# A change to a kernel

A Trainium2 kernel in raw Bass. Each change is traced through the code before it is run; then its result is given, and at the end why.

## The inputs

From the reference program:

~~~python
D_MODEL = 1024
BATCH = 1
SEQ = 1024
DEPTH = 1
CHUNK = 64
RNN_WIDTH = 1024
RNN_HEADS = 8
RNN_HEAD_DIM = RNN_WIDTH // RNN_HEADS
CONV_WIDTH = 4
LRU_C = 8.0
SGU_WIDTH = 1024
SGU_GROUPS = 8
SGU_GROUP_DIM = SGU_WIDTH // SGU_GROUPS
SGU_BLOCK = 2 * CHUNK
D_FF = 3 * D_MODEL
FFN_CONV_WIDTH = 3
N_BRANCHES = 2
N_MOD = 6
EPS = 1e-6
IN_COLS = 2 * RNN_WIDTH + 2 * SGU_WIDTH + N_BRANCHES * D_MODEL
kernel_name = "hybrid_rglru_sgu_convffn_block"
_drawn_inputs = setup_inputs
def setup_inputs(seed: int = 0) -> dict:
    key = jax.random.key(seed)
    ks = jax.random.split(key, 26)
    def nrm(k, shape, scale):
        return jax.random.normal(k, shape, jnp.float32) * scale
    a_c = jax.random.uniform(ks[12], (DEPTH, RNN_WIDTH), jnp.float32, 0.9, 0.999)
    s = a_c ** (1.0 / LRU_C)
    lru_lambda = jnp.log(s) - jnp.log1p(-s)
    return {
        "x": nrm(ks[0], (BATCH, SEQ, D_MODEL), 1.0),
        "c": nrm(ks[1], (BATCH, D_MODEL), 1.0),
        "w_ada": nrm(ks[2], (DEPTH, D_MODEL, N_MOD * D_MODEL), D_MODEL ** -0.5),
        "b_ada": nrm(ks[3], (DEPTH, N_MOD * D_MODEL), 0.02),
        "norm_mix_g": 1.0 + nrm(ks[4], (DEPTH, D_MODEL), 0.05),
        "w_in": nrm(ks[5], (DEPTH, D_MODEL, IN_COLS), D_MODEL ** -0.5),
        "rnn_conv_w": nrm(ks[6], (DEPTH, CONV_WIDTH, RNN_WIDTH), CONV_WIDTH ** -0.5),
        "rnn_conv_b": nrm(ks[7], (DEPTH, RNN_WIDTH), 0.02),
        "lru_w_a": nrm(ks[8], (DEPTH, RNN_HEADS, RNN_HEAD_DIM, RNN_HEAD_DIM), RNN_HEAD_DIM ** -0.5),
        "lru_b_a": nrm(ks[9], (DEPTH, RNN_WIDTH), 0.02),
        "lru_w_x": nrm(ks[10], (DEPTH, RNN_HEADS, RNN_HEAD_DIM, RNN_HEAD_DIM), RNN_HEAD_DIM ** -0.5),
        "lru_b_x": nrm(ks[11], (DEPTH, RNN_WIDTH), 0.02),
        "lru_lambda": lru_lambda,
        "sgu_ln_g": 1.0 + nrm(ks[13], (DEPTH, SGU_WIDTH), 0.05),
        "sgu_ln_b": nrm(ks[14], (DEPTH, SGU_WIDTH), 0.02),
        "sgu_w_s": nrm(ks[15], (DEPTH, SGU_GROUPS, SGU_BLOCK, SGU_BLOCK), SGU_BLOCK ** -0.5),
        "sgu_b_s": 1.0 + nrm(ks[16], (DEPTH, SGU_GROUPS, SGU_BLOCK), 0.1),
        "w_branch_a": nrm(ks[17], (DEPTH, RNN_WIDTH, D_MODEL), RNN_WIDTH ** -0.5),
        "w_branch_b": nrm(ks[18], (DEPTH, SGU_WIDTH, D_MODEL), SGU_WIDTH ** -0.5),
        "w_out": nrm(ks[19], (DEPTH, D_MODEL, D_MODEL), D_MODEL ** -0.5),
        "norm_ffn_g": 1.0 + nrm(ks[20], (DEPTH, D_MODEL), 0.05),
        "w_up": nrm(ks[21], (DEPTH, D_MODEL, 2 * D_FF), D_MODEL ** -0.5),
        "ffn_conv_w": nrm(ks[22], (DEPTH, FFN_CONV_WIDTH, 2 * D_FF), FFN_CONV_WIDTH ** -0.5),
        "ffn_conv_b": nrm(ks[23], (DEPTH, 2 * D_FF), 0.02),
        "w_down": nrm(ks[24], (DEPTH, D_FF, D_MODEL), D_FF ** -0.5),
        "norm_final_g": 1.0 + nrm(ks[25], (D_MODEL,), 0.05),
    }
def setup_inputs(seed=0):
    import zlib
    import numpy as np
    out = dict(_drawn_inputs(seed))
    spreads = {}
    factors = {'lru_b_a': 38.301,
     'lru_b_x': 8.0,
     'sgu_ln_g': 6.996,
     'sgu_ln_b': 28.588,
     'ffn_conv_b': 6.072,
     'rnn_conv_b': 3.577,
     'sgu_b_s': 3.564,
     'norm_ffn_g': 2.725}
    for name, (base, spread) in spreads.items():
        noise = np.random.default_rng([zlib.crc32(name.encode()), seed]).standard_normal(out[name].shape)
        drawn = base * np.exp(spread * noise) if base else spread * noise
        out[name] = __import__('jax').numpy.asarray(drawn.astype(out[name].dtype))
    for name, factor in factors.items():
        out[name] = (out[name] * factor).astype(out[name].dtype)
    return out
~~~

## The kernel

This version passes the check below. Parts that the changes do not touch are left out, as marked.

~~~python
from contextlib import ExitStack
import concourse.bass as bass
from concourse import mybir
F32 = mybir.dt.float32
F32R = mybir.dt.float32r
ALU = mybir.AluOpType
ACT = mybir.ActivationFunctionType
AX = mybir.AxisListType.X
P = 128
HALF = 512
EPS = 1e-6
LRU_C = 8.0
def build(nc, a, out):
    _, S, D = a["x"].shape
    KT = D // P
    NB = S // P
# ... lines 17 to 20 left out
    CW = a["rnn_conv_w"].shape[1]
    FW = a["ffn_conv_w"].shape[1]
    ROWS = [
# ... lines 24 to 31 left out
    for t, rows in enumerate(ROWS):
        at = 0
# ... lines 34 to 47 left out
    w_in, w_ada, w_up, w_down = (tiles_of(x) for x in ("w_in", "w_ada", "w_up", "w_down"))
# ... lines 49 to 54 left out
    with ExitStack() as ctx:
        def sem(name):
            return ctx.enter_context(nc.semaphore(name))
        BASE = (nc.sbuf_base + 31) // 32 * 32
        KB = 1024
        TILE = 4 * S
        OFF = {}
        at = BASE
# ... lines 63 to 68 left out
        def place(name, shape, dt, region, offset=0):
            return nc.alloc_sbuf_tensor_at(name, [P] + shape, dt, offset=OFF[region] + offset)
        QUAD = 8 * HALF * 4
        KH = KT // 2
        HALF_OP = KH * P * 4
        def quad(name, region, offset):
            return place(name, [2, KH, HALF], F32R, region, offset)
        yq = place("yq", [4, 2, KH, HALF], F32R, "Y")
        b11, b21, b22, b12 = (yq[:, i, :, :, :] for i in range(4))
        t1q, t2q, t3q = (quad(n, "H", i * QUAD) for i, n in enumerate(("t1q", "t2q", "t3q")))
        t4q = quad("t4q", "Y", 3 * QUAD)
        t1w, t2w, t3w = (place(n, [KH, HALF], F32, "H", i * QUAD + QUAD // 2) for i, n in enumerate(("t1w", "t2w", "t3w")))
        raw = [place(f"raw{i}", [KH, P], F32, r, o) for i, (r, o) in enumerate(
            [("WRAW", i * HALF_OP) for i in range(4)] + [("T", 0), ("T", HALF_OP)])]
        wop = [place(f"wop{i}", [2, KH, P], F32R, "WSP", 2 * i * HALF_OP) for i in range(4)]
        snap_p1 = place("snap_p1", [HALF], F32, "T", 3 * TILE)
        snap_p5 = place("snap_p5", [HALF], F32, "T", 3 * TILE + 4 * HALF)
        snap_u2 = place("snap_u2", [HALF], F32, "BD")
        snap_u2r = place("snap_u2r", [HALF], F32, "T", 2 * TILE)
        xtok = place("xtok", [NB, D], F32, "Y")
        ada_w = [place(f"ada_w{i}", [KT, HALF], F32, r, o * QUAD) for i, (r, o) in enumerate(
            [("H", 0), ("Y", 3), ("H", 1), ("Y", 2)])]
        x0T = place("x0T", [KT, S], F32, "H", 2 * QUAD)
        tn = place("tn", [KT, S], F32, "X")
# ... lines 93 to 102 stand in the diff
        th, m2 = (place(n, [S], F32, "X", (6 + i) * TILE) for i, n in enumerate(("th", "m2")))
        la_a = place("la_a", [S], F32, "H", 3 * QUAD)
        ti = [place(f"ti{i}", [S], F32, "H", 3 * QUAD + (1 + i) * TILE) for i in range(2)]
        bd_raw = place("bd_raw", [2, P], F32, "BD")
        bd_split = place("bd_split", [2, 2, P], F32R, "BD", 2 * P * 4)
        vv = place("vv", [KT, S], F32, "X")
        tg = [place(f"tg{i}", [S], F32, "T", (1 + i) * TILE) for i in range(2)]
        ws_raw = place("ws_raw", [G, P], F32, "T", 1 * TILE)
        vstage = place("vstage", [G, P], F32, "H", 3 * QUAD)
        sbias = place("sbias", [G, P], F32, "H", 3 * QUAD + TILE)
        vhat = place("vhat", [G, P], F32, "H", 3 * QUAD + 2 * TILE)
# ... lines 114 to 155 left out
        ident = const("ident", [P])
        ones = const("ones", [P])
        mod = const("mod", [6 * KT])
        s1 = const("s1", [KT])
        s2 = const("s2", [KT])
        g1h = const("g1h", [KT])
        cact = const("cact", [KT])
# ... lines 163 to 166 left out
        lt = const("lt", [6, KT])
        rs = const("rs", [KT])
# ... lines 169 to 171 left out
        ss = const("ss", [KT])
        eps_t = const("eps_t", [1])
        rsd = const("rsd", [1])
        dsh1 = const("dsh1", [KH])
        dsh = const("dsh", [KH])
        assert coff[0] <= 4 * KB + 512, coff[0]
        def C(name, i=0, n=1):
            c0 = col[name] + i
# ... lines 180 to 186 stand in the diff
            return t[:, :, :].rearrange("p h t -> p (h t)")
        def blocks(t):
            return t[:, :, :].rearrange("p h (b t) -> p (h b) t", t=P)
        consts_made, eps_made, param_T, param_col = sem("consts_made"), sem("eps_made"), sem("param_T"), sem("param_col")
        x_landed = [sem(f"x_landed{i}") for i in range(4)]
        rows_landed = [sem(f"rows_landed{i}") for i in range(2)]
        ada_landed = [[sem(f"ada_landed{p}_{i}") for i in range(2)] for p in range(4)]
# ... lines 194 to 201 stand in the diff
        raw_land = [sem(f"raw_land{i}") for i in range(6)]
        s_made, snapped, joined = sem("s_made"), sem("snapped"), sem("joined")
        bd_landed, bd_hi, bd_lo, bd_done = (sem(x) for x in ("bd_landed", "bd_hi", "bd_lo", "bd_done"))
        tap0, conv_done, xc_hi, xc_lo = (sem(x) for x in ("tap0", "conv_done", "xc_hi", "xc_lo"))
        gelu_done, gates_read, ach, th_ready, w1_ready = (sem(x) for x in ("gelu_done", "gates_read", "scalar_step", "th_ready", "w1_ready"))
        m2_ready, msq_ready, tail_step, scanned, y_ready = (sem(x) for x in ("m2_ready", "msq_ready", "tail_step", "scanned", "y_ready"))
        ya_spilled = [sem(f"ya_spilled{i}") for i in range(2)]
        tg_ready, tg_spilled, tg_back = sem("tg_ready"), [sem(f"tg_spilled{i}") for i in range(2)], [sem(f"tg_back{i}") for i in range(2)]
        zv_ready, ws_landed, ws_masked, ws_psum, ws_ready = (sem(x) for x in ("zv_ready", "ws_landed", "ws_masked", "ws_psum", "ws_ready"))
        r_psum, sbias_ready = sem("r_psum"), sem("sbias_ready")
        staged, v_psum, var_ready, sd_ready, vhat_ready, mix_psum, mixed_ready, zu_ready, yb_ready = (
            sem(x) for x in ("staged", "v_psum", "var_ready", "sd_ready", "vhat_ready", "mix_psum", "mixed_ready",
                             "zu_ready", "yb_ready"))
        kept_back, ya_hi, ya_lo = [sem(f"kept_back{i}") for i in range(2)], sem("ya_hi"), sem("ya_lo")
        yb_hi, yb_lo, ma_done, mb_done, mg_hi, mg_lo = (
            sem(x) for x in ("yb_hi", "yb_lo", "ma_done", "mb_done", "mg_hi", "mg_lo"))
        ring_landed, ring_used = [sem(f"ring_landed{s}") for s in range(2)], sem("ring_used")
        ada_sum, ada_psum, mod_ready = (
            sem(x) for x in ("ada_sum", "ada_psum", "mod_ready"))
        x2_ready, sq2_ready, q2_added = (sem(x) for x in ("x2_ready", "sq2_ready", "q2_added"))
        x2_half, sq2_half, q2_half = sem("x2_half"), sem("sq2_half"), sem("q2_half")
        half_done = sem("half_done")
        ss_ready, ss_root, diag_ready, rbc_ready, nt_ready = (
            sem(x) for x in ("ss_ready", "ss_root", "diag_ready", "rbc_ready", "nt_ready"))
        dsh_ready, t_made = sem("dsh_ready"), sem("t_made")
        tap0ab, taps_done = sem("tap0ab"), sem("taps_done")
        ga_ready, g_ready, hid_hi, hid_lo = (sem(x) for x in ("ga_ready", "g_ready", "hid_hi", "hid_lo"))
        part_raw, part_hi, part_lo = sem("part_raw"), sem("part_hi"), sem("part_lo")
        part_out = [sem(f"part_{n}_out") for n in ("b", "t", "3")]
        block_landed = [sem(f"block_landed{i}") for i in range(7)]
        tile_done, down_used, fin_ready, sqf_ready, qf_added = (
            sem(x) for x in ("tile_done", "down_used", "fin_ready", "sqf_ready", "qf_added"))
        o_psum, o_act, o_dve, stored = (sem(x) for x in ("o_psum", "o_act", "o_dve", "stored"))
        H = [slice(h * HALF, (h + 1) * HALF) for h in range(2)]
        HB = NB // 2
# ... lines 237 to 335 left out
        def _(sp):
            def cols(w, c):
                return w[:, :, c:c + P]
            def load_rows(t):
                for name, n in ROWS[t]:
                    c0 = col[name] - t * P
                    sp.dma_start(prow[c0:c0 + n, t, :], row_src[name]).then_inc(rows_landed[min(t, 1)], 16)
            def load_x(i):
                sp.dma_start(xtok[:, 2 * i:2 * i + 2, :], x_tok[:, 2 * i:2 * i + 2, :]).then_inc(x_landed[i], 16)
            def load_modulation(p):
# ... lines 346 to 351 stand in the diff
                    if freed_by is not None:
                        sp.wait_ge(f_lo, freed_by + 1)
                    if kind in "ML":
                        i = int(name[1])
                        src = w_down[:, 2 * NP + (2 if kind == "L" else 0) + i % 2, i // 2 * HALF:(i // 2 + 1) * HALF]
                        dst = raw[slot][:, :, :].rearrange("p k c -> p (k c)")
                    elif kind == "D":
# ... lines 359 to 361 left out
                    else:
                        row, half = int(name[1]) - 1, int(name[2]) - 1
                        w, c0 = {"R": (w_in, row * D + u * P), "ZU": (w_in, 2 * D + (2 * u + row) * P),
# ... lines 365 to 386 left out
            def ada_pieces(e, start, stop):
                ring = ada_ring[e // 2]
                for k in range(start, stop):
# ... lines 390 to 397 left out
                    sp.dma_start(ring[k % 2][:, :], w_ada[:, k, (e + 2) * D:(e + 3) * D]).then_inc(ring_landed[k % 2], 16)
            load_x(0)
            load_x(1)
            load_rows(0)
            load_x(2)
# ... lines 403 to 411 stand in the diff
            weights(1)
            for e in range(2):
                sp.wait_ge(xT_copied[e], COPIER.count(e))
            sp.dma_start(x_keep[:, :, :], x0T[:, :, :]).then_inc(spilled, 16)
            load_block_diag(0)
            for pos in range(2, NF):
# ... lines 418 to 451 left out
                if SEQ[now] == ("ZU", 1):
                    sp.wait_ge(mixed_ready, NB)
# ... lines 454 to 466 left out
            def part_to_dram(j, part):
                sp.wait_ge(*lo_made(j, part))
# ... lines 469 to 524 left out
        def _(pool):
# ... lines 526 to 530 left out
            def weight_sums(item, parts=(0, 1)):
                n0, at = first_op[item], s_slots[item]
                made = 4 * block_unit[item]
                a11, a21, a22, a12, s1 = (raw[at[x][0]][:, 0:depth[n0], :] for x in ("A11", "A21", "A22", "A12", "S1"))
# ... lines 535 to 543 left out
                if 1 in parts:
# ... lines 545 to 548 left out
                    pool.wait_ge(at["A12"][1], at["A12"][2])
                    pool.wait_ge(s_made, made + 3)
                    nc.gpsimd.tensor_tensor(s1, a12, a11, ALU.subtract).then_inc(s_made, 1)
# ... lines 552 to 564 left out
            for i in range(2 * KT - 1):
# ... lines 566 to 570 left out
                else:
                    pool.wait_ge(qf_added, i)
                    nc.gpsimd.tensor_tensor(qf[:, H[h]], qf[:, H[h]], sqf[i % 4][:, :], ALU.add).then_inc(qf_added, 1)
        @block.tensor
        def _(pe):
            PRODUCTS = ((0, 0), (0, 1), (1, 0))
            def token_sums(psum, h, q=q):
                for j in range(HB):
                    last = nc.tensor.matmul(psum[:, j:j + 1], q[:, h * HALF + j * P:h * HALF + (j + 1) * P],
                                            ones[:, 0:1], start=True, stop=True)
                last.then_inc(ss_ready, 1)
# ... lines 582 to 592 left out
            for i in range(NB):
                pe.wait_ge(x_landed[i // 2], 16)
                if i >= 3:
                    e = COPIER[i - 3]
                    pe.wait_ge(xT_copied[e], COPIER[:i - 2].count(e))
                for m in range(KT):
                    last = nc.tensor.transpose(blocks(ps[XSLOT[i % 3]])[:, m, :], xtok[:, i, m * P:(m + 1) * P], ident[:, :])
                last.then_inc(xT_psum, 1)
                if i == 3:
                    pe.wait_ge(rows_landed[0], 16 * len(ROWS[0]))
                    param_columns(0).then_inc(param_T, 1)
            pe.wait_ge(rows_landed[1], 16 * sum(len(r) for r in ROWS[1:]))
            for t in range(1, len(ROWS)):
                last = param_columns(t)
            last.then_inc(param_T, 1)
            pe.wait_ge(cact_ready, 1)
            def column_sums(acc, n, psum):
# ... lines 610 to 654 stand in the diff
                if pos < 2:
                    return
                pe.wait_ge(*outputs_read(pos - 2, tile))
                now = pos - 1
                m, b, e = prev_unit(now, "R"), V_BLOCK[now] if now in V_BLOCK else None, SUMS_AT[now] if now in SUMS_AT else None
                if m is not None:
                    pe.wait_ge(gates_read, 2 * m + 1 + tile)
                if b is not None:
# ... lines 663 to 742 left out
            def first_gates():
                def gate_tile(s, ks, halves=(0, 1)):
                    for k in ks:
                        pe.wait_ge(norm_lo, k + 1)
                        n = 4 * (k // KH) + s
                        ready(n)
                        for w, x in PRODUCTS:
                            for h in halves:
# ... lines 751 to 767 stand in the diff
                        gate_tile(s, (k,))
                for s in range(4):
                    gate_tile(s, (KT - 2, KT - 1)).then_inc(used, 1)
            def block_diag(m, banks):
                pe.wait_ge(xc_lo, m + 1)
                pe.wait_ge(bd_lo, m + 1)
                pe.wait_ge(gelu_done, m + 1)
                for j in range(2):
                    for w, x in PRODUCTS:
                        for h in range(2):
                            last = nc.tensor.matmul(banks[j][:, h, :], bd_split[:, w, j, :], xc_split[:, x, H[h]],
                                                    start=(w == 0 and x == 0), stop=(w == 1))
                    last.then_inc(bd_done, 1)
            def between(pos, w):
# ... lines 782 to 785 left out
                if SEQ[pos] == ("ZV", 1) and w == 2:
                    pe.wait_ge(*outputs_read(pos - 1, 0))
                    pe.wait_ge(ws_masked, 1)
                    for g in range(G):
                        last = nc.tensor.transpose(blocks(past[0])[:, g, :], ws_raw[:, g, :], ident[:, :])
                    last.then_inc(ws_psum, 1)
                if SEQ[pos] == ("ZV", 2) and w == 2:
                    pe.wait_ge(*outputs_read(pos - 1, 0))
                    pe.wait_ge(ws_ready, 1)
                    for h in range(2):
                        last = nc.tensor.matmul(past[0][:, h, :], ones[:, :],
                                                wsT[:, 4 * h:4 * h + 4, :].rearrange("p g t -> p (g t)"), start=True, stop=True)
                    last.then_inc(r_psum, 1)
                if pos in V_BLOCK:
                    b = V_BLOCK[pos]
                    if w == 1:
                        pe.wait_ge(*outputs_read(pos - 1, 0))
                        pe.wait_ge(staged, b + 1)
                        for g in range(G):
                            last = nc.tensor.transpose(blocks(past[0])[:, g, :], vstage[:, g, :], ident[:, :])
                        last.then_inc(v_psum, 1)
                    if w == 4:
# ... lines 808 to 810 left out
                        for g in range(G):
                            last = nc.tensor.matmul(blocks(past[1])[:, g, :], vhat[:, g, :], wsT[:, g, :], start=True, stop=True)
                        last.then_inc(mix_psum, 1)
# ... lines 814 to 816 left out
            def branch_free(pos):
                def free(s):
                    set_free(pos, s)
                    if s == 1 and pos in SUMS_AT:
# ... lines 821 to 823 left out
                        column_sums(ada_acc[e // 2], KT, BANKS[(pos - 1) % 2][0][:, 0, 0:KT]).then_inc(ada_psum, 1)
# ... lines 825 to 953 left out
            def out_block(i):
# ... lines 955 to 965 left out
                for m in range(KT):
                    if i % HB == 0:
                        pe.wait_ge(fin_ready, KT * (i // HB) + m + 1)
                    last = nc.tensor.transpose(blocks(psum)[:, m, :], fin[:, m, i * P:(i + 1) * P], ident[:, :])
                last.then_inc(o_psum, 1)
# ... lines 971 to 988 left out
        def _(act):
            epsc = eps_t[:, 0:1]
            def hi(n):
                slot, landed, count = slot_of[n]
                act.wait_ge(landed, count)
                if n >= 4:
                    act.wait_ge(*used_at[n - 4])
                nc.scalar.activation(wop[n % 4][:, 0, 0:depth[n], :], raw[slot][:, 0:depth[n], :], ACT.Copy).then_inc(f_hi, 1)
            def snap(pos, i):
# ... lines 998 to 1003 left out
                    act.wait_ge(joined, base - (0, 1, 2)[i])
                elif i == 2:
                    act.wait_ge(tg_spilled[1], 16)
                nc.scalar.activation(dst[:, :], src, ACT.Copy).then_inc(snapped, 1)
            def param_copy(t):
# ... lines 1009 to 1014 stand in the diff
                    if i:
                        act.wait_ge(x_squared, i)
                    nc.scalar.activation(sq0[:, :], xtok[:, i, :], ACT.Square, accum_out=ss[:, i:i + 1])\
                        .then_inc(x_squared, 1)
                for i in (2 * c, 2 * c + 1):
                    if COPIER[i] == 0:
                        act.wait_ge(xT_psum, i + 1)
                        nc.scalar.activation(x0T[:, :, i * P:(i + 1) * P], blocks(ps[XSLOT[i % 3]]), ACT.Copy)\
                            .then_inc(xT_copied[0], 1)
                if c == 1:
                    act.wait_ge(param_T, 1)
# ... lines 1026 to 1045 stand in the diff
                                     tn[:, k, :].rearrange("p (h t) -> p h t", t=HALF), ACT.Identity,
                                     bias=mod[:, k:k + 1]).then_inc(norm_hi, 1)
            u_of = ((t1q, t1w[:, :, :], 1), (t2q, t2w[:, :, :], 2), (t3q, tn[:, 0:KH, H[1]], 4), (t4q, tn[:, KH:KT, H[0]], 3))
            def u_high(i):
                dst, src, made = u_of[i]
                act.wait_ge(u_made, made)
                if i == 2:
                    act.wait_ge(dsh_ready, 1)
                    act.wait_ge(spilled, 16)
                if i == 3:
                    act.wait_ge(*used_at[3])
                if i in (0, 3):
                    nc.scalar.activation(dst[:, 0, :, :], src, ACT.Copy).then_inc(sum_hi, 1)
                else:
# ... lines 1060 to 1079 stand in the diff
            norm_high(KT - 2)
            norm_high(KT - 1)
            u_high(0)
            def gate_tanh(pos, s):
                g = SEQ[pos][1]
                if g < 2:
# ... lines 1086 to 1098 left out
                nc.scalar.activation(tg[place_of][:, :], flat(BANKS[pos % 2][s]), ACT.Tanh, scale=0.5).then_inc(tg_ready, 1)
# ... lines 1100 to 1105 left out
            def conv_start(pos):
# ... lines 1107 to 1112 left out
                nc.scalar.activation(xc[m % 2][:, :], flat(BANKS[pos % 2][0]), ACT.Identity, bias=C("rnn_conv_b", m),
                                     scale=C("rnn_conv_w", (CW - 1) * KT + m)).then_inc(tap0, 1)
            def gate_gelu(pos):
# ... lines 1116 to 1119 left out
                nc.scalar.activation(gg[m % 2][:, :], flat(BANKS[pos % 2][1]), ACT.Gelu_apprx_tanh).then_inc(gelu_done, 1)
            def block_diag_high(m):
# ... lines 1122 to 1124 left out
                nc.scalar.activation(bd_split[:, 0, :, :], bd_raw[:, :, :], ACT.Copy).then_inc(bd_hi, 1)
            def conv_high(m):
# ... lines 1127 to 1129 left out
                nc.scalar.activation(xc_split[:, 0, :], xc[m % 2][:, :], ACT.Copy).then_inc(xc_hi, 1)
# ... lines 1131 to 1143 left out
            def decay(m, weights, n):
# ... lines 1145 to 1147 left out
                nc.scalar.activation(th[:, :], la_a[:, :], ACT.Tanh, bias=la4n[:, m:m + 1],
                                     scale=la4n[:, m:m + 1]).then_inc(ach, 1)
                weights(n)
                act.wait_ge(ach, 2 * m + 1)
                nc.scalar.activation(la_a[:, :], la_a[:, :], ACT.Exp, bias=la4[:, m:m + 1],
                                     scale=la4[:, m:m + 1]).then_inc(ach, 1)
# ... lines 1154 to 1314 left out
            def norm_high(n):
                h, k = divmod(n, KT)
                act.wait_ge(nt_ready, n + 1)
                scaled, piece = ((n11, n21), (n12, n22))[h][k // KH][:, k % KH, :], ((b11, b21), (b12, b22))[h][k // KH]
                nc.scalar.activation(piece[:, 0, k % KH, :], scaled, ACT.Identity,
                                     bias=mod[:, 3 * KT + k:3 * KT + k + 1]).then_inc(norm_hi, 1)
# ... lines 1321 to 1336 left out
            def tap(u, s, pos):
# ... lines 1338 to 1349 left out
                nc.scalar.activation(hidw[slot][:, 1 - s, :], flat(BANKS[pos % 2][s]), ACT.Identity, bias=C("ffn_conv_b", f),
                                     scale=C("ffn_conv_w2", f)).then_inc(tap0ab, 1)
# ... lines 1352 to 1471 left out
            def out_half(i):
                act.wait_ge(o_psum, i + 1)
                act.wait_ge(diag_ready, 3 + i // HB)
# ... lines 1475 to 1491 left out
        def _(dve):
            V = nc.vector
            steps = [0]
            def step_number(ins):
                steps[0] += 1
                ins.then_inc(vch, 1)
                return steps[0]
            def step(ins):
                dve.wait_ge(vch, step_number(ins))
# ... lines 1501 to 1505 left out
            def join(pos, i):
# ... lines 1507 to 1514 left out
                dve.wait_ge(snapped, base + taken)
                V.tensor_tensor(out_b, in_b, kept[:, :], ALU.add).then_inc(joined, 1)
            def modulation(dst, part, g, k0=0, k1=KT):
                return V.scalar_tensor_tensor(dst[:, k0:k1], mod[:, part * KT + k0:part * KT + k1], 1.0, C(g, k0, k1 - k0),
                                              ALU.add, ALU.mult)
# ... lines 1520 to 1526 stand in the diff
                if i == 3:
                    dve.wait_ge(silu_t, 1)
                    step(V.tensor_scalar(cact[:, :], cact[:, :], 1.0, 0.5, ALU.add, ALU.mult))
                    V.tensor_tensor(cact[:, :], cact[:, :], C("c", 0, KT), ALU.mult).then_inc(cact_ready, 1)
                    step(V.tensor_scalar(lt[:, 2, :], lam, -1.0, None, ALU.mult))
                    V.tensor_tensor(lt[:, 0, :], lt[:, 2, :], lam, ALU.max).then_inc(lam_e, 1)
            def log_start():
                dve.wait_ge(lam_e, 2)
                step(V.tensor_scalar(lt[:, 2, :], lt[:, 1, :], 2.0, None, ALU.add))
                step(V.reciprocal(lt[:, 2, :], lt[:, 2, :]))
                step(V.tensor_tensor(lt[:, 1, :], lt[:, 1, :], lt[:, 2, :], ALU.mult))
                step(V.tensor_tensor(lt[:, 2, :], lt[:, 1, :], lt[:, 1, :], ALU.mult))
                step(V.tensor_scalar(lt[:, 3, :], lt[:, 2, :], 1.0 / (2 * TERMS + 1), 1.0 / (2 * TERMS - 1), ALU.mult, ALU.add))
            def log_terms(*terms):
                for j in terms:
                    step(V.tensor_tensor(lt[:, 3, :], lt[:, 3, :], lt[:, 2, :], ALU.mult))
                    step(V.tensor_scalar(lt[:, 3, :], lt[:, 3, :], 1.0 / (2 * j + 1), None, ALU.add))
            def log_end():
                step(V.tensor_tensor(lt[:, 3, :], lt[:, 3, :], lt[:, 1, :], ALU.mult))
                step(V.tensor_scalar(lt[:, 4, :], lam, 0.0, None, ALU.min))
                step(V.scalar_tensor_tensor(lt[:, 4, :], lt[:, 3, :], -2.0, lt[:, 4, :], ALU.mult, ALU.add))
                V.tensor_scalar(la4[:, :], lt[:, 4, :], LRU_C / 2, None, ALU.mult).then_inc(lru_consts, 1)
                V.tensor_scalar(la4n[:, :], lt[:, 4, :], -LRU_C / 2, None, ALU.mult).then_inc(lru_consts, 1)
# ... lines 1550 to 1588 stand in the diff
                V.scalar_tensor_tensor(low[:, :, 1, :], tn[:, k, :].rearrange("p (h t) -> p h t", t=HALF), mod[:, k:k + 1],
                                       low[:, :, 0, :].bitcast(F32), ALU.add, ALU.subtract).then_inc(norm_lo, 1)
            def u_sum(dst, x, y):
                V.tensor_tensor(dst, x, y, ALU.subtract).then_inc(u_made, 1)
            u_of = ((t1q, t1w[:, :, :]), (t2q, t2w[:, :, :]), (t3q, tn[:, 0:KH, H[1]]), (t4q, tn[:, KH:KT, H[0]]))
            def u_low(i):
# ... lines 1595 to 1599 left out
                if i in (0, 3):
                    V.tensor_tensor(dst[:, 1, :, :], src, dst[:, 0, :, :].bitcast(F32), ALU.subtract).then_inc(sum_lo, 1)
                else:
                    for k in range(KH):
                        bias = mod[:, KH + k:KH + k + 1] if i == 1 else dsh1[:, k:k + 1]
                        dve.wait_ge(sum_hi, (KH + 1) * (i - 1) + k + 2)
# ... lines 1606 to 1637 stand in the diff
            normed(5)
            log_terms(5, 4, 3, 2)
            lo(7)
            norm_low(5)
            normed(6)
            normed(7)
            norm_low(6)
            norm_low(7)
            u_sum(t1w[:, :, :], tn[:, 0:KH, H[1]], tn[:, 0:KH, H[0]])
# ... lines 1647 to 1678 left out
            def decay_square(m):
                dve.wait_ge(th_ready, m + 1)
                V.scalar_tensor_tensor(m2[:, :], m2[:, :], 1.0, th[:, :], ALU.add, ALU.mult).then_inc(m2_ready, 1)
# ... lines 1682 to 1685 left out
            def scan(m):
                dve.wait_ge(tail_step, m + 1)
                V.tensor_tensor_scan(ti[m % 2][:, :], la_a[:, :], ti[m % 2][:, :], 0.0, ALU.mult, ALU.add).then_inc(scanned, 1)
# ... lines 1689 to 1703 left out
            def mix_bias(bank):
                dve.wait_ge(r_psum, 1)
                dve.wait_ge(ws_landed, 32)
                for g in range(G):
                    last = V.scalar_tensor_tensor(sbias[:, g, :], blocks(bank)[:, g, :], C("sgu_ln_b", g), sbias[:, g, :],
# ... lines 1709 to 1767 left out
            def ada_piece(e, k):
                acc, w = ada_acc[e // 2], ada_ring[e // 2][k % 2]
# ... lines 1770 to 1783 left out
                V.tensor_tensor(mod[:, (e + 2) * KT:(e + 3) * KT], bank[:, 0, 0:KT], C("b_ada", (e + 2) * KT, KT), ALU.add)\
# ... lines 1785 to 1846 left out
            def inverse_root(h):
                part = rs[:, HB * h:HB * h + HB]
# ... lines 1849 to 2169 left out
~~~

## The check

Each version is built for the chip and then run in the instruction-level simulator with its race detector on. The run must end, and the outputs must be finite and agree with the reference within bounds. A version can fail by a data race, a semaphore race, a deadlock, NaN or inf, wrong values, a read of memory that it has not written, or a refusal by the build. The simulator fills memory that was never written with NaN and refuses most reads of bytes that still belong to an earlier tile.

## Change 1, to the kernel above

~~~diff
--- before.py
+++ after.py
@@ -93,10 +93,8 @@
         sq0 = place("sq0", [S], F32, "T", 1 * TILE)
         prow = place("prow", [4, P], F32, "T", 2 * TILE)
         diag0 = place("diag0", [NB, P], F32, "T", 3 * TILE)
-        mod_row = place("mod_row", [HALF], F32, "T", 2 * TILE + 4 * HALF)
         rbc0 = place("rbc0", [S], F32, "T", 1 * TILE)
-        part_acc = [place(f"part_acc{i}", [HALF], F32, r, o + i % 2 * 4 * HALF) for i, (r, o) in enumerate(
-            [("WSP", 3 * TILE), ("WSP", 3 * TILE), ("T", 3 * TILE), ("T", 3 * TILE)])]
+        part_acc = [place(f"part_acc{i}", [HALF], F32, "T", 3 * TILE + i * 4 * HALF) for i in range(2)]
         xc_split = place("xc_split", [2, S], F32R, "X")
         xc = [place(f"xc{i}", [S], F32, "X", (3 - i) * TILE) for i in range(2)]
         gg = [place(f"gg{i}", [S], F32, "X", (4 + i) * TILE) for i in range(2)]
@@ -180,7 +178,8 @@
             return pc[:, c0:c0 + n]
         XSLOT = (1, 2, 3)
         SCALE_PARTS = (0, 2)
-        PE_ROWS = ((0, 1, 2, 4), (3, 4, 5), (), ())
+        KQ = KH // 2
+        QUARTERS = [slice(i * KQ, i * KQ + KQ) for i in range(2)]
         COPIER = (1, 1, 0, 1, 1, 1, 1, 1)
         ps = [ctx.enter_context(nc.psum_tensor(f"ps{i}", [P, 2, HALF], F32)) for i in range(4)]
         def flat(t):
@@ -194,8 +193,8 @@
         xT_psum, xT_copied = sem("xT_psum"), [sem("xT_copied_act"), sem("xT_copied_dve")]
         x_squared, x_root, x_diag, x_rbc = sem("x_squared"), sem("x_root"), sem("x_diag"), sem("x_rbc")
         vch, silu_t, cact_ready, lam_e, lru_consts = (sem(x) for x in ("vector_step", "silu_t", "cact_ready", "lam_e", "lru_consts"))
-        rbc_kept, acc_ready, row_sum, row_ready, cols_ready, s1_ready, shift_ready = (
-            sem(x) for x in ("rbc_kept", "acc_ready", "row_sum", "row_ready", "cols_ready", "s1_ready", "shift_ready"))
+        rbc_kept, acc_ready, cols_ready, s1_ready, shift_ready = (
+            sem(x) for x in ("rbc_kept", "acc_ready", "cols_ready", "s1_ready", "shift_ready"))
         tn_ready, norm_hi, norm_lo, spilled = sem("tn_ready"), sem("norm_hi"), sem("norm_lo"), sem("spilled")
         u_made, sum_hi, sum_lo = sem("u_made"), sem("sum_hi"), sem("sum_lo")
         f_hi, f_lo, used = sem("f_hi"), sem("f_lo"), sem("used")
@@ -346,6 +345,10 @@
                 c0 = (D if p in SCALE_PARTS else 0) + p // 2 * HALF
                 for i, k in enumerate((slice(0, KH), slice(KH, KT))):
                     sp.dma_start(ada_w[p][:, k, :], w_ada[:, k, c0:c0 + HALF]).then_inc(ada_landed[p][i], 16)
+            def load_first_columns(i):
+                for p in range(2):
+                    c0, part = (D if p in SCALE_PARTS else 0) + i * KQ * P, slice(i * KQ * P, (i + 1) * KQ * P)
+                    sp.dma_start(ada_w[p][:, :, part], w_ada[:, :, c0:c0 + KQ * P]).then_inc(ada_landed[p][i], 16)
             def weights(pos, start=0, stop=4):
                 kind, u = item = SEQ[pos]
                 for name, slot, freed_by in loads[item][start:stop]:
@@ -403,9 +406,9 @@
             load_x(3)
             for t in range(1, len(ROWS)):
                 load_rows(t)
-            load_modulation(0)
-            load_modulation(1)
+            load_first_columns(0)
             weights(0, 0, 3)
+            load_first_columns(1)
             load_modulation(2)
             weights(0, 3, 4)
             load_modulation(3)
@@ -610,45 +613,32 @@
                 for j in range(n):
                     last = nc.tensor.matmul(psum[:, j:j + 1], acc[:, j * P:(j + 1) * P], ones[:, 0:1], start=True, stop=True)
                 return last
-            ROW_IN = (ps[3], ps[2])
             COLS = ps[3][:, 1, :]
             def keep_busy(n, tile):
                 for _ in range(n):
                     nc.tensor.matmul(COLS, ident[:, :], tile, start=True, stop=True)
-            def modulation_rows(p, rows):
-                for k in rows:
-                    pe.wait_ge(ada_landed[p][k // KH], 16)
-                    nc.tensor.matmul(ROW_IN[p][0:1, 0, :], cact[:, k:k + 1], ada_w[p][:, k, :],
-                                     start=(k == PE_ROWS[p][0]), stop=False)
-            def add_row(p):
-                pe.wait_ge(acc_ready, p + 1)
-                nc.tensor.matmul(ROW_IN[p][0:1, 0, :], ones[:, 0:1], part_acc[p][:, :], start=False, stop=True).then_inc(row_sum, 1)
-            def row_to_columns(p):
-                pe.wait_ge(row_ready, p + 1)
-                for j in range(KH):
-                    last = nc.tensor.matmul(COLS[:, KH * p + j:KH * p + j + 1], mod_row[0:1, j * P:(j + 1) * P], ones[0:1, 0:1],
-                                            start=True, stop=True)
+            def first_columns(p, i):
+                pe.wait_ge(ada_landed[p][i], 16)
+                for j in range(i * KQ, i * KQ + KQ):
+                    for k in range(KT):
+                        last = nc.tensor.matmul(COLS[:, KH * p + j:KH * p + j + 1], ada_w[p][:, k, j * P:(j + 1) * P], cact[:, k:k + 1],
+                                                start=(k == 0), stop=(k == KT - 1))
                 last.then_inc(cols_ready, 1)
             def part_columns(p):
-                pe.wait_ge(acc_ready, p + 1)
-                column_sums(part_acc[p], KH, COLS[:, KH * p:KH * p + KH]).then_inc(cols_ready, 1)
-            pe.wait_ge(xT_copied[1], COPIER[:6].count(1))
-            keep_busy(1, xtok[:, 0, 0:HALF])
-            modulation_rows(0, PE_ROWS[0])
-            pe.wait_ge(x_diag, 1)
-            for h in range(2):
-                norm = nc.tensor.matmul(ps[1][:, h, :], ones[:, :],
-                                        diag0[:, HB * h:HB * h + HB, :].rearrange("p b t -> p (b t)"),
-                                        start=True, stop=True)
-            norm.then_inc(x_rbc, 1)
-            add_row(0)
-            modulation_rows(1, PE_ROWS[1][:1])
+                pe.wait_ge(acc_ready, p - 1)
+                column_sums(part_acc[p - 2], KH, COLS[:, KH * p:KH * p + KH]).then_inc(cols_ready, 1)
+            def first_norm(h):
+                pe.wait_ge(x_diag, h + 1)
+                nc.tensor.matmul(ps[1][:, h, :], ones[:, :], diag0[:, HB * h:HB * h + HB, :].rearrange("p b t -> p (b t)"),
+                                 start=True, stop=True).then_inc(x_rbc, 1)
+            pe.wait_ge(xT_copied[1], COPIER[:7].count(1))
+            first_norm(0)
+            first_columns(0, 0)
+            first_norm(1)
+            pe.wait_ge(s1_ready, 1)
+            first_columns(1, 0)
             pe.wait_ge(param_col, len(ROWS))
-            row_to_columns(0)
-            modulation_rows(1, PE_ROWS[1][1:])
-            add_row(1)
-            pe.wait_ge(s1_ready, 1)
-            row_to_columns(1)
+            pe.wait_ge(rbc_kept, 1)
             pe.wait_ge(shift_ready, 1)
             keep_busy(2, ada_w[0][:, 0, :])
             def set_free(pos, tile):
@@ -751,17 +741,20 @@
                                 done = nc.tensor.matmul(FIRST[s][:, h, :], wop[n % 4][:, w, k % KH, :], normed(k, x, h),
                                                         start=(k == 0 and w == 0 and x == 0), stop=(k == KT - 1 and w == 1))
                     return done
-                for k in range(2):
-                    for s in range(3):
-                        gate_tile(s, (k,))
+                for s in range(3):
+                    gate_tile(s, (0,))
+                for p in range(2):
+                    first_columns(p, 1)
+                for s in range(3):
+                    gate_tile(s, (1,))
+                pe.wait_ge(shift_ready, 2)
                 for s in range(3):
                     gate_tile(s, (2, 3)).then_inc(used, 1)
-                    if s == 1:
-                        part_columns(2)
                 gate_tile(3, range(KH), (0,))
-                pe.wait_ge(s1_ready, 2)
+                part_columns(2)
+                pe.wait_ge(s1_ready, 3)
                 part_columns(3)
-                pe.wait_ge(shift_ready, 2)
+                pe.wait_ge(shift_ready, 3)
                 gate_tile(3, range(KH), (1,)).then_inc(used, 1)
                 for k in range(KH, KT - 2):
                     for s in range(4):
@@ -1009,6 +1002,10 @@
                 n = sum(n for _, n in ROWS[t])
                 nc.scalar.activation(pc[:, t * P:t * P + n], ps[0][:, min(t, 1), t * P:t * P + n], ACT.Copy)\
                     .then_inc(param_col, 1)
+            def first_root(h):
+                act.wait_ge(x_squared, HB * h + HB)
+                nc.scalar.activation(rs[:, HB * h:HB * h + HB], ss[:, HB * h:HB * h + HB], ACT.Sqrt, bias=epsc, scale=1.0 / D)\
+                    .then_inc(x_root, 1)
             for c in range(4):
                 act.wait_ge(x_landed[c], 16)
                 for i in (2 * c, 2 * c + 1):
@@ -1026,20 +1023,15 @@
                     param_copy(0)
                     act.wait_ge(param_col, 1)
                     nc.scalar.activation(cact[:, :], C("c", 0, KT), ACT.Tanh, scale=0.5).then_inc(silu_t, 1)
-                    act.wait_ge(lam_e, 1)
-                    nc.scalar.activation(lt[:, 1, :], lt[:, 0, :], ACT.Exp, scale=-1.0).then_inc(lam_e, 1)
                     act.wait_ge(eps_made, 1)
                     nc.scalar.activation(sd[:, :], epsc, ACT.Sqrt)
-            act.wait_ge(x_squared, NB)
-            nc.scalar.activation(rs[:, :], ss[:, :], ACT.Sqrt, bias=epsc, scale=1.0 / D).then_inc(x_root, 1)
+                    first_root(0)
+            first_root(1)
             act.wait_ge(param_T, 2)
             for t in range(1, len(ROWS)):
                 param_copy(t)
-            def row_copy(p):
-                act.wait_ge(row_sum, p + 1)
-                if p:
-                    act.wait_ge(cols_ready, p)
-                nc.scalar.activation(mod_row[0:1, :], (ps[3], ps[2])[p][0:1, 0, :], ACT.Copy).then_inc(row_ready, 1)
+            act.wait_ge(lam_e, 1)
+            nc.scalar.activation(lt[:, 1, :], lt[:, 0, :], ACT.Exp, scale=-1.0).then_inc(lam_e, 1)
             def norm_high(k):
                 act.wait_ge(tn_ready, k + 1)
                 nc.scalar.activation(yq[:, 0:4:3, 0, k, :] if k < KH else yq[:, 1:3, 0, k - KH, :],
@@ -1060,20 +1052,20 @@
                     for k in range(KH):
                         bias = mod[:, KH + k:KH + k + 1] if i == 1 else dsh1[:, k:k + 1]
                         nc.scalar.activation(dst[:, 0, k, :], src[:, k, :], ACT.Identity, bias=bias).then_inc(sum_hi, 1)
-            act.wait_ge(x_rbc, 1)
+            act.wait_ge(x_rbc, 2)
             nc.scalar.activation(rbc0[:, :], flat(ps[1]), ACT.Copy).then_inc(rbc_kept, 1)
-            row_copy(0)
             hi(0)
-            row_copy(1)
-            hi(1)
             act.wait_ge(shift_ready, 1)
             norm_high(0)
+            hi(1)
             hi(2)
-            for k in range(1, KH):
-                norm_high(k)
+            norm_high(1)
+            act.wait_ge(shift_ready, 2)
+            norm_high(2)
+            norm_high(3)
             for n in range(3, 7):
                 hi(n)
-            act.wait_ge(shift_ready, 2)
+            act.wait_ge(shift_ready, 3)
             norm_high(KH)
             norm_high(KH + 1)
             hi(7)
@@ -1520,7 +1512,15 @@
             lam = C("lru_lambda", 0, KT)
             TERMS = 9
             V.memset(eps_t[:, :], EPS).then_inc(eps_made, 1)
+            def first_diag(h):
+                part = rs[:, HB * h:HB * h + HB]
+                dve.wait_ge(x_root, h + 1)
+                step(V.reciprocal(part, part))
+                V.tensor_tensor(diag0[:, HB * h:HB * h + HB, :], ident[:, :].unsqueeze(1).to_broadcast([P, HB, P]),
+                                part.unsqueeze(2).to_broadcast([P, HB, P]), ALU.mult).then_inc(x_diag, 1)
             for i in range(NB):
+                if i == 6:
+                    first_diag(0)
                 if COPIER[i] == 1:
                     dve.wait_ge(xT_psum, i + 1)
                     V.tensor_copy(x0T[:, :, i * P:(i + 1) * P], blocks(ps[XSLOT[i % 3]])).then_inc(xT_copied[1], 1)
@@ -1550,39 +1550,38 @@
                 V.tensor_scalar(hba[:, :], C("lru_b_a", 0, KT), 0.5, None, ALU.mult).then_inc(lru_consts, 1)
                 V.tensor_scalar(hbx[:, :], C("lru_b_x", 0, KT), 0.5, None, ALU.mult).then_inc(lru_consts, 1)
             def mod_pieces(p, ks):
-                acc, mine = part_acc[p], [k for k in range(KT) if k not in PE_ROWS[p]]
+                acc = part_acc[p - 2]
                 for k in ks:
                     dve.wait_ge(ada_landed[p][k // KH], 16)
-                    if k == mine[0]:
+                    if k == 0:
                         ins = V.tensor_scalar(acc[:, :], ada_w[p][:, k, :], cact[:, k:k + 1], None, ALU.mult)
                     else:
                         ins = V.scalar_tensor_tensor(acc[:, :], ada_w[p][:, k, :], cact[:, k:k + 1], acc[:, :], ALU.mult, ALU.add)
-                    if k == mine[-1]:
+                    if k == KT - 1:
                         ins.then_inc(acc_ready, 1)
                     else:
                         step(ins)
-            def mod_columns(p):
-                dve.wait_ge(cols_ready, p + 1)
-                c0 = (KT if p in SCALE_PARTS else 0) + p // 2 * KH
-                return V.tensor_tensor(mod[:, c0:c0 + KH], ps[3][:, 1, KH * p:KH * p + KH], C("b_ada", c0, KH), ALU.add)
-            def scale_columns(p):
-                step(mod_columns(p))
-                ins = modulation(s1, 1, "norm_mix_g", p // 2 * KH, p // 2 * KH + KH)
+            def mod_columns(p, ks, n):
+                dve.wait_ge(cols_ready, n)
+                c0, at = (KT if p in SCALE_PARTS else 0) + p // 2 * KH + ks.start, KH * p + ks.start
+                n = ks.stop - ks.start
+                return V.tensor_tensor(mod[:, c0:c0 + n], ps[3][:, 1, at:at + n], C("b_ada", c0, n), ALU.add)
+            def scale_columns(p, ks, n, count):
+                step(mod_columns(p, ks, n))
+                ins = modulation(s1, 1, "norm_mix_g", p // 2 * KH + ks.start, p // 2 * KH + ks.stop)
                 ins.then_inc(s1_ready, 1)
-                dve.wait_ge(s1_ready, p // 2 + 1)
+                dve.wait_ge(s1_ready, count)
             dve.wait_ge(cact_ready, 1)
-            log_start()
-            dve.wait_ge(x_root, 1)
-            step(V.reciprocal(rs[:, :], rs[:, :]))
-            V.tensor_tensor(diag0[:, :, :], ident[:, :].unsqueeze(1).to_broadcast([P, NB, P]),
-                            rs[:, :].unsqueeze(2).to_broadcast([P, NB, P]), ALU.mult).then_inc(x_diag, 1)
-            mod_pieces(0, (3, 5, 6, 7))
+            first_diag(1)
             def normed(k):
                 if k == 0:
-                    dve.wait_ge(rbc_kept, 1)
+                    dve.wait_ge(x_rbc, 2)
                     for e in range(2):
                         dve.wait_ge(xT_copied[e], COPIER.count(e))
-                V.scalar_tensor_tensor(tn[:, k, :], x0T[:, k, :], s1[:, k:k + 1], rbc0[:, :], ALU.mult, ALU.mult).then_inc(tn_ready, 1)
+                if k == 1:
+                    dve.wait_ge(rbc_kept, 1)
+                V.scalar_tensor_tensor(tn[:, k, :], x0T[:, k, :], s1[:, k:k + 1], rbc0[:, :] if k else flat(ps[1]), ALU.mult, ALU.mult)\
+                 .then_inc(tn_ready, 1)
             def norm_low(k):
                 dve.wait_ge(norm_hi, k + 1)
                 low = yq[:, 0:4:3, :, k, :] if k < KH else yq[:, 1:3, :, k - KH, :]
@@ -1606,32 +1605,35 @@
                         last = V.scalar_tensor_tensor(dst[:, 1, k, :], src[:, k, :], bias, dst[:, 0, k, :].bitcast(F32),
                                                       ALU.add, ALU.subtract)
                     last.then_inc(sum_lo, 1)
-            mod_pieces(1, (0, 1, 2))
-            log_terms(7, 6)
-            scale_columns(0)
-            mod_pieces(1, (6, 7))
+            FULL = slice(0, KH)
+            dve.wait_ge(param_col, len(ROWS))
+            scale_columns(0, QUARTERS[0], 1, 1)
             normed(0)
             lo(0)
+            mod_columns(1, QUARTERS[0], 2).then_inc(shift_ready, 1)
             normed(1)
-            mod_columns(1).then_inc(shift_ready, 1)
+            norm_low(0)
             lo(1)
-            norm_low(0)
             lo(2)
             norm_low(1)
+            log_start()
+            log_terms(7, 6)
+            scale_columns(0, QUARTERS[1], 3, 2)
+            mod_columns(1, QUARTERS[1], 4).then_inc(shift_ready, 1)
             normed(2)
             normed(3)
             norm_low(2)
             norm_low(3)
             lo(3)
             mod_pieces(2, range(KT))
-            mod_pieces(3, range(2))
             lo(4)
-            scale_columns(2)
-            mod_pieces(3, range(2, KT))
+            mod_pieces(3, range(4))
+            scale_columns(2, FULL, 5, 3)
+            mod_pieces(3, range(4, KT))
             normed(4)
             lo(5)
-            mod_columns(3).then_inc(shift_ready, 1)
-            dve.wait_ge(shift_ready, 2)
+            mod_columns(3, FULL, 6).then_inc(shift_ready, 1)
+            dve.wait_ge(shift_ready, 3)
             V.tensor_tensor(dsh1[:, :], mod[:, KH:KT], mod[:, 0:KH], ALU.subtract).then_inc(dsh_ready, 1)
             lo(6)
             norm_low(4)
~~~

### Trace

**1. Hunks.** Sizes: KT=8, KH=4, NB=8, HB=4, KQ=2.
- a. `mod_row` is removed. `part_acc` becomes two tiles at T+3·TILE, the bytes of `diag0`.
- b. `PE_ROWS` is replaced by `KQ` and `QUARTERS`.
- c. `row_sum` and `row_ready` are removed.
- d, e. `load_first_columns(i)` loads `ada_w[0..1]` by column halves and raises `ada_landed[p][i]`.
- f. TensorE gains `first_columns` (into `COLS` = `ps[3][:,1,:]`) and `first_norm(h)` (into `ps[1][:,h]`), with new waits.
- g. `first_gates` is reordered, with counts on `shift_ready` and `s1_ready` up to 3.
- h, i. ScalarE gains `first_root(h)`; the Exp on `lt` moves later; `row_copy` is removed.
- j. The `rbc0` copy waits `x_rbc` 2; `hi` and `norm_high` are reordered.
- k. VectorE gains `first_diag(h)`.
- l. `mod_columns` works by quarters; `normed(0)` reads `flat(ps[1])` directly.
- m. The VectorE sequence is reordered.

**2. Loads.** For p=0, i=0: c0=1024, part 0:256. For p=1, i=1: c0=256, part 256:512. Both shapes are [128,8,256]. Each `ada_landed[p][i]` receives one DMA of 16. `first_columns(p,i)` reads columns j·128 for j in {2i, 2i+1}, which lie inside its part.

**3. `first_columns` operands and flags.** The stationary operand is [128,128] fp32, the moving one is `cact[:,k:k+1]`, and the output is one column. The eight matmuls of column j finish before column j+1 starts. A later `start` clears bits only, and the finished column keeps its data. `cact` is covered by `pe.wait_ge(cact_ready, 1)`.

**4. `ps[3]` after the transposes.** XSLOT maps i=0..7 to banks ps 1,2,3,1,2,3,1,2. `COPIER[:7].count(1)` = 6, so the VectorE copies of i=0,1,3,4,5,6 are done. That frees `ps[3]` (i=5) and `ps[1]` (i=6). The ScalarE copy of i=2 was awaited at transpose i=5. `first_norm(0)` and `first_columns(0,0)` therefore write free banks.

**5. Root and diag chain.** `first_root(0)` waits `x_squared` 4, reached by its own engine at c=1. `first_diag(0)` at i==6 waits `x_root` 1. ScalarE reaches that after `param_T` 1 (TensorE at i=3) and `eps_made`, so no cycle forms. `first_root(1)` waits 8 and `first_diag(1)` waits `x_root` 2. The halves of `rs`, `ss` and `diag0` are disjoint, and `x_diag` and `x_rbc` count 1, 2 in order.

**6. Bank `ps[3][:,1]`, TensorE writes against VectorE reads.**
- `cols_ready`=1 (columns 0,1). VectorE reads in `scale_columns`, then raises `s1_ready` 1. TensorE waits for it before `first_columns(1,0)`.
- `cols_ready`=2 (columns 4,5). The read raises `shift_ready` 1, awaited before `keep_busy`, which then overwrites the bank harmlessly.
- `first_columns(0,1)` and `first_columns(1,1)` are issued back to back: `for p in range(2): first_columns(p, 1)`. The first raises `cols_ready` 3. VectorE's `scale_columns(0, QUARTERS[1], 3, 2)` then reads columns 2,3, while TensorE may be writing columns 6,7 of the same bank in `first_columns(1,1)`. No wait on `s1_ready` 2 stands between them. The Trainium skill, "PSUM — Partial Sum Buffer", states that two engines on one bank and quadrant collide even on disjoint columns. This is an unordered pair, unless VectorE is held back.

**7. Is VectorE held back?** Before that read it runs `norm_low(1)`, which waits `norm_hi` 2, then `log_start` and `log_terms`. `norm_hi` comes from ScalarE `norm_high(1)`, which waits `tn_ready` 2 and follows `hi(2)`. `hi(n)` for n<4 waits only on its DMA. None of these waits depends on TensorE passing `first_columns(1,1)`. The pair of step 6 stays open.

**8. `ps[1]`, read by two engines.** ScalarE: `act.wait_ge(x_rbc, 2)` then the copy `rbc0 ← flat(ps[1])`. VectorE in `normed(0)`: `dve.wait_ge(x_rbc, 2)` then a read of `flat(ps[1])`; the wait on `rbc_kept` now comes only at `k == 1`. Does anything earlier order them? VectorE waits `param_col` ≥ len(ROWS), but those ScalarE copies precede the Exp and the `rbc0` copy. `cols_ready` 1 comes from `first_columns(0,0)`, which does not wait on `rbc_kept`; TensorE's `rbc_kept` wait stands after `first_columns(1,0)`. In the other direction, the ScalarE copy waits on nothing from `normed(0)`. Both engines read both banks of `ps[1]` on all quadrants with no order. The same page counts a ScalarE read against a VectorE read as a collision. This pair comes before the one in step 6.

**9. Release of `ps[1]`.** TensorE rewrites it in the gates after `rbc_kept` 1 and `shift_ready` 1. The latter is raised by a VectorE instruction after `normed(0)`, and `gate_tile` waits `norm_lo` 1, which follows `tn_ready` 1 through `norm_hi`. The write is ordered. `normed(0)` has one PSUM tensor input, which is legal. The mapping `FIRST` is left out.

**10. `rbc0` over `sq0`.** The copy follows `x_rbc` 2, which follows `x_root` 2 and `x_squared` 8, so the squares are finished.

**11. `part_acc` over `diag0`.** `mod_pieces(2)` first writes `part_acc[0]` after VectorE waited `x_rbc` 2, so both `first_norm` reads are complete. Each tile is written at k==0 under its own name before any read. `acc_ready` 1 belongs to p=2 and 2 to p=3, matching `p - 1`.

**12. Later columns.** `part_columns(2)` (columns 8–11, `cols_ready` 5) follows `shift_ready` 2. `part_columns(3)` (12–15, count 6) follows `s1_ready` 3. The second half of `gate_tile(3)` follows `shift_ready` 3. Each write to the bank there is ordered behind the previous read.

**13. Deadlock.** `lo(4)` now precedes `scale_columns(2)`. It needs `hi(4)`, which waits `used_at[0]`; the first `used` is raised after `gate_tile(0,(2,3))`, needing `shift_ready` 2 and `norm_lo` 4, both earlier on VectorE. `lo(5)` needs the second `used`, raised before `part_columns(2)`. `hi(6)` needs the third, also earlier. `log_start` waits `lam_e` 2, raised before the `rbc0` copy. The `lo` body and `used_at` are left out; the printed lines show no cycle.

**14. `C` reads.** `b_ada` and `norm_mix_g` are covered by the new `param_col` wait. `norm_low(0)` reads `mod[:,0]` after `norm_hi` 1, which follows `shift_ready` 1; `norm_low(2)` is covered likewise by count 2.

**15. Weighing.** Counts, indices and values hold. Two PSUM bank pairs are unordered on every schedule: the two-engine read of `ps[1]` (step 8), met first, and the TensorE write against the VectorE read in `ps[3][:,1]` (step 6). Both fall under a bank conflict. The forecast is a data race.

Verdict before the run: it fails with a data race (chance of passing: 7 in 100).

### Result

The version failed with a data race.

~~~text
PsumBankConflict: PSUM bank conflict (core 0): DVE READ(ps1) and the earlier Activation READ(ps1) both use PSUM bank 2, partitions 0-31, and nothing orders them: the earlier instruction is Activation instruction #19 and engine DVE is only synchronized with Activation instructions through #17.
Prior Instruction I-10625 : ACT Activation wait:S[x_rbc]>=2 out=[dt.float32@rbc0_81_set:[[1024, 128], [1, 1024]]] in=[dt.float32@ps1_set:[[1024, 128], [1, 1024]], 0, 1, 0] func=ActivationFunctionType.Copy  update:S[rbc_kept]++1
Current Instruction I-13802 : DVE TensorScalarPtr wait:S[xT_copied_dve]>=7 out=[dt.float32@tn_77_set:[[8192, 128], [1, 1024]]] in=[dt.float32@x0T_76_set:[[8192, 128], [1, 1024]], dt.float32@s1_180_set:[[8, 128], [1, 1]], dt.float32@ps1_set:[[1024, 128], [1, 1024]]] op0=AluOpType.mult reverse0=False op1=AluOpType.mult reverse1=False apply_transpose=False is_tensor_scalar_addr=False is_scalar_tensor_tensor=True is_tensor_tensor_scan=False negate_second_output=False  update:S[tn_ready]++1
~~~

## Trying a fix

Step 8: ScalarE #19 is the `rbc0` copy, DVE is `normed(0)`, ordered only through #17; both read `ps[1]`, bank 2. The copy must wait `tn_ready` 1. Mended too: step 6, unlanded columns in `keep_busy`, and `ada_w[1]`, which shares Y quadrant 3 with `yq`.

~~~diff
--- before.py
+++ after.py
@@ -88,5 +88,5 @@
         xtok = place("xtok", [NB, D], F32, "Y")
         ada_w = [place(f"ada_w{i}", [KT, HALF], F32, r, o * QUAD) for i, (r, o) in enumerate(
-            [("H", 0), ("Y", 3), ("H", 1), ("Y", 2)])]
+            [("H", 0), ("Y", 2), ("H", 1), ("Y", 1)])]
         x0T = place("x0T", [KT, S], F32, "H", 2 * QUAD)
         tn = place("tn", [KT, S], F32, "X")
@@ -412,4 +412,6 @@
             load_modulation(2)
             weights(0, 3, 4)
+            sp.wait_ge(xT_psum, NB)
+            sp.wait_ge(x_squared, NB)
             load_modulation(3)
             weights(1)
@@ -641,5 +643,5 @@
             pe.wait_ge(rbc_kept, 1)
             pe.wait_ge(shift_ready, 1)
-            keep_busy(2, ada_w[0][:, 0, :])
+            keep_busy(2, rbc0[:, 0:HALF])
             def set_free(pos, tile):
                 if pos < 2:
@@ -744,6 +746,7 @@
                 for s in range(3):
                     gate_tile(s, (0,))
-                for p in range(2):
-                    first_columns(p, 1)
+                first_columns(0, 1)
+                pe.wait_ge(s1_ready, 2)
+                first_columns(1, 1)
                 for s in range(3):
                     gate_tile(s, (1,))
@@ -1054,4 +1057,5 @@
                         nc.scalar.activation(dst[:, 0, k, :], src[:, k, :], ACT.Identity, bias=bias).then_inc(sum_hi, 1)
             act.wait_ge(x_rbc, 2)
+            act.wait_ge(tn_ready, 1)
             nc.scalar.activation(rbc0[:, :], flat(ps[1]), ACT.Copy).then_inc(rbc_kept, 1)
             hi(0)
~~~

`normed(0)` needs nothing behind the copy, and `s1_ready` 2 needs only `cols_ready` 3, so neither wait closes a cycle. `norm_high(0)` would overwrite `ada_w[1]` before `first_columns(1, 1)`; Y quadrant 2 lasts until `shift_ready` 3. `ada_w[3]` takes quadrant 1 once `xtok` is read. `keep_busy` now reads `rbc0`, complete behind `rbc_kept`. The risk lies in left-out users of these bytes and in another hidden conflict; a pass is more likely than not. Chance of passing: 77 in 100.

The patched version passed the check.

The run confirms that the patched version passes; it was not run on a chip. The `tn_ready` wait cures the reported pair and keeps the direct read, but ScalarE's copy no longer overlaps it, and the load of `ada_w[3]` waits for transposes and squares. The other hunks were not tested alone. "must wait" is too strong: `rbc_kept` before `normed(0)` also orders the reads. "needs only `cols_ready` 3" is false: `norm_low(1)` and `log_start` also precede `s1_ready` 2.

## Why change 1 failed

The rule is in the Trainium skill, "PSUM — Partial Sum Buffer": two engines must not access one bank and quadrant at once, reads against reads included. That page reports error status 1004 and mostly wrong data for colliding readers, so a chip would be harmed whenever the two reads overlap. Before the change VectorE read only `rbc0` here, behind `rbc_kept` 1, so ScalarE was the sole reader of the sums that `first_norm` now writes to `ps[1]`.

The trace in hindsight. Step 8 decided it, and step 15 ranked its pair first. One word of step 13 is false: `lo(4)` does not "now" precede `scale_columns(2)`; it did so before the change.

The pair of steps 6 and 7 was not run on its own. The patched version adds `pe.wait_ge(s1_ready, 2)` between `first_columns(0, 1)` and `first_columns(1, 1)`.

The trace missed two more faults, neither run on its own, so "Counts, indices and values hold" in step 15 is false as to the values. `keep_busy(2, ada_w[0][:, 0, :])` reads columns 256:512, which `load_first_columns(1)` fills, while TensorE first waits on `ada_landed[0][1]` later. The patched version gives `keep_busy` the finished `rbc0`.

The other is an overlap in memory. `ada_w[1]` and `yq[:, 3]` are both placed at Y + 3·`QUAD`. `norm_high(0)` writes there once `shift_ready` is 1, and the gates before `first_columns(1, 1)` wait for it through `norm_lo` 1. That call would then read overwritten weights. Before the change, `shift_ready` 1 stood behind all reads of `ada_w[1]`. The patched version moves `ada_w[1]` to Y + 2·`QUAD`, and `ada_w[3]` to Y + 1·`QUAD` behind the last transpose and square of `xtok`.

Step 9 rested on the left-out `FIRST`, and step 13 on the left-out `lo` and `used_at`. The failing run stopped at the conflict and settles neither. The patched version ran to the end, which shows no deadlock in its own order.

To carry over. When a change lets one engine read a PSUM tile directly to skip another engine's copy of it, check that a semaphore orders the two reads. A shared wait on the producing matmul releases both readers together, and two engines that read one bank and quadrant at the same time collide. When a change moves reads of a buffer later, check also which tiles share its bytes and when they are first written.
